# A change to a kernel

A Trainium2 kernel in Tile for eight cores. Each change is traced through the code before it is run; then its result is given, and at the end why.

## The inputs

From the reference program:

~~~python
D_MODEL = 1024
BATCH = 1
SEQ = 2048
DEPTH = 2
GRID_W = 64
CTX_LEN = 256
N_MIXERS = 3
NORM_EPS = 1e-6
A_WIDTH = 2 * D_MODEL
A_CHUNK = 128
A_GROUPS = 8
B_WIDTH = 2 * D_MODEL
B_WINDOWS = (2, 4, 8, 16)
B_GROUP_W = B_WIDTH // len(B_WINDOWS)
C_HEAD_DIM = 64
C_Q_HEADS = D_MODEL // C_HEAD_DIM
C_KV_HEADS = C_Q_HEADS // 4
C_GROUP = C_Q_HEADS // C_KV_HEADS
C_QW = C_Q_HEADS * C_HEAD_DIM
C_KVW = C_KV_HEADS * C_HEAD_DIM
C_WINDOW = 128
C_BLOCK = 128
ROPE_THETA = 10000.0
kernel_name = 'hybrid_gmlp_pool_swa_prefix_dit'
_first_inputs = setup_float32
_narrow_inputs = setup_float32
~~~

The reference program's inputs, by name, type and shape, before any split over the cores:

~~~text
x: bfloat16 [1, 2048, 1024]
c: bfloat16 [1, 1024]
ctx: bfloat16 [1, 256, 1024]
c_ctx: bfloat16 [1024]
ada_w: bfloat16 [2, 1024, 3072]
ada_b: bfloat16 [2, 3072]
norm_g: bfloat16 [2, 1024]
final_g: bfloat16 [1024]
gmlp_w_in: bfloat16 [1, 1024, 6144]
gmlp_vnorm_g: bfloat16 [1, 2048]
gmlp_vnorm_b: bfloat16 [1, 2048]
gmlp_w_s: bfloat16 [1, 8, 128, 128]
gmlp_b_s: bfloat16 [1, 8, 128]
gmlp_w_out: bfloat16 [1, 2048, 1024]
pool_w_in: bfloat16 [1, 1024, 4096]
pool_w_grp: bfloat16 [1, 4, 512, 512]
pool_scale: bfloat16 [1, 2048]
pool_w_out: bfloat16 [1, 2048, 1024]
attn_w_in: bfloat16 [0, 1024, 2560]
attn_sink: bfloat16 [0, 16]
attn_w_out: bfloat16 [0, 1024, 1024]
~~~

## The kernel

This version passes the check below.

~~~python
import ml_dtypes
import numpy as np
import concourse.bass as bass
import concourse.tile as tile
from concourse import mybir
from concourse.libnrt import ArmIdentity
from concourse.kernels.custom_comms.operand import get_peer_info
BF = mybir.dt.bfloat16
F32 = mybir.dt.float32
ACT = mybir.ActivationFunctionType
ALU = mybir.AluOpType
ENG = mybir.EngineType
ALL8 = ("core_a", "core_b", "hbm")
EPS = 1e-6
WINDOWS = (2, 4, 8, 16)
SEQ = 2048
RING = 7
T = 256
D = 1024
W2 = 2048
WARM = 30
def input_shard_spec():
    return {
        "x": (None, ALL8, None),
        "c": (None, ALL8),
        "ada_w": (None, ALL8, None),
    }
def _tables():
    tab = np.zeros((8, 128, 80), np.float32)
    for r in range(8):
        for g, w in enumerate(WINDOWS):
            for e in range(16):
                t = r * T + (e if e < 8 else T - 16 + e)
                cnt = min(t + w // 2, SEQ) - max(t - w // 2, 0)
                tab[r, :, g * 16 + e] = w / cnt
        for e in range(8):
            if r > 0:
                tab[r, 64 + (r - 1) * 8 + e, 64 + e] = 1.0
            if r < 7:
                tab[r, (r + 1) * 8 + e, 72 + e] = 1.0
    eye = np.eye(128, dtype=np.float32)
    s2 = np.array([[float(r % 16 == q) for q in range(16)] for r in range(128)], np.float32)
    return tab, np.concatenate([eye, s2], axis=1).astype(ml_dtypes.bfloat16)
def kernel(tc, ins, outs):
    nc = tc.nc
    out = outs[0]
    groups = [list(range(8))]
    edge_np, const_np = _tables()
    edge_dram = nc.inline_tensor(edge_np, name="edge_table")
    const_dram = nc.inline_tensor(const_np, name="const_table")
    pid = nc.partition_id()
    def after(inst, dep, why):
        tc.add_manual_dep(
            inst.ins, dep.ins.name,
            mybir.DependencyInfo(mybir.DependencyClass.Sync, mybir.DependencyReason.DATA), reason=why,
        )
    with (
        tc.sbuf_pool(name="const", bufs=1) as cp,
        tc.sbuf_pool(name="work", bufs=2) as sp,
        tc.sbuf_pool(name="wts", bufs=RING) as wp,
        tc.sbuf_pool(name="big", bufs=1) as vp,
        tc.psum_pool(name="psum", bufs=6) as pp,
        tc.psum_pool(name="psmall", bufs=2) as ps,
        tc.tile_pool(name="dram", bufs=1, space=bass.MemoryType.DRAM) as dp,
    ):
        c_col = cp.tile([128, 1], BF, name="c_col")
        nc.scalar.dma_start(c_col[:], ins["c"][:, :].rearrange("o p -> p o"), allow_slow_non_contiguous=True)
        ktab = cp.tile([128, 144], BF, name="ktab")
        eye_b = ktab[:, 0:128]
        s16 = ktab[:, 128:144]
        nc.scalar.dma_start(ktab[:], const_dram[:, :])
        ada0 = wp.tile([128, 2048], BF, name="ada0", tag="w")
        x_sb = cp.tile([128, 2, D], BF, name="x_sb", tag="XH")
        for c in range(2):
            nc.sync.dma_start(x_sb[:, c, :], ins["x"][0, c * 128 : (c + 1) * 128, :])
            nc.sync.dma_start(ada0[:, c * 1024 : (c + 1) * 1024], ins["ada_w"][0, :, c * 1024 : (c + 1) * 1024])
        wv = vp.tile([128, 4, 8, 512], BF, name="wv", tag="W4")
        def load_v(j, k0, kn, gate=None):
            src = ins["gmlp_w_in"][0][:, 2048 + j * 512 : 2048 + (j + 1) * 512].rearrange("(k p) n -> p k n", p=128)
            d = nc.sync.dma_start(wv[:, j, k0 : k0 + kn, :], src[:, k0 : k0 + kn, :])
            if gate is not None:
                after(d, gate, "behind an exchange")
        prow = cp.tile([112, 128], BF, name="prow")
        nc.sync.dma_start(prow[48:96, :], ins["ada_b"][:, :].rearrange("l (k p) -> (l k) p", p=128))
        nc.sync.dma_start(prow[0:16, :], ins["norm_g"][:, :].rearrange("l (k p) -> (l k) p", p=128))
        load_v(0, 0, 2)
        nc.sync.dma_start(prow[16:32, :], ins["gmlp_vnorm_g"][0].rearrange("(k p) -> k p", p=128))
        nc.sync.dma_start(prow[32:48, :], ins["pool_scale"][0].rearrange("(k p) -> k p", p=128))
        nc.sync.dma_start(prow[96:112, :], ins["gmlp_vnorm_b"][0].rearrange("(k p) -> k p", p=128))
        load_v(0, 2, 2)
        ones_b = cp.tile([128, 128], BF, name="ones_b")
        nc.vector.memset(ones_b[:], 1.0)
        condz = cp.tile([128, 256], BF, name="condz")
        nc.vector.memset(condz[:], 0.0)
        neg_half = cp.tile([128, 8], F32, name="neg_half")
        nc.vector.memset(neg_half[:], -0.5)
        warm = cp.tile([128, 1], F32, name="warm")
        nc.vector.memset(warm[:], 0.0)
        nc.scalar.activation(warm[:], warm[:], ACT.Gelu_apprx_tanh)
        def rsqrt_mean(dst, src, n, scale):
            nc.vector.tensor_scalar(dst, src, scale, EPS, ALU.mult, ALU.add)
            nc.gpsimd.tensor_tensor(dst, dst, neg_half[:, 0:n], ALU.pow)
        def wload(src, gate=None):
            t = wp.tile([128, 8, 512], BF, name="wchunk", tag="w")
            d = nc.sync.dma_start(t[:], src.rearrange("(k p) n -> p k n", p=128))
            if gate is not None:
                after(d, gate, "behind an exchange")
            return t
        def wload_rows(src, gate=None):
            t = wp.tile([128, 4, 1024], BF, name="wchunk_r", tag="w")
            d = nc.sync.dma_start(t[:], src.rearrange("(k p) n -> p k n", p=128))
            if gate is not None:
                after(d, gate, "behind an exchange")
            return t
        w_in = ins["gmlp_w_in"][0]
        gvt = cp.tile([128, 2, W2], BF, name="gvt", tag="YP")
        gv = [gvt[:, c, :] for c in range(2)]
        vst = [sp.tile([128, 4, 6], F32, name=f"vst{c}", tag=f"vst{c}", bufs=1) for c in range(2)]
        def v_out(j, c, pv):
            nc.scalar.activation(gv[c][:, j * 512 : (j + 1) * 512], pv[:], ACT.Gelu_apprx_tanh)
            nc.vector.bn_stats(vst[c][:, j, :], gv[c][:, j * 512 : (j + 1) * 512])
        wsT = cp.tile([128, 8, 128], BF, name="wsT")
        sbias = cp.tile([128, 16, 128], F32, name="sbias", tag="SB")
        def spatial_weights(wsr):
            for h in range(2):
                pw = pp.tile([128, 4, 128], F32, name="pw", tag="b")
                for g in range(4):
                    nc.tensor.matmul(pw[:, g, :], wsr[:, h * 4 + g, :], eye_b, start=True, stop=True)
                nc.scalar.copy(wsT[:, h * 4 : h * 4 + 4, :], pw[:])
        rsum = cp.tile([128, 8, 128], F32, name="rsum", tag="X1")
        def spatial_bias():
            for h in range(2):
                pr = ps.tile([128, 4, 128], F32, name="pr", tag="s")
                nc.tensor.matmul(pr[:].rearrange("p g q -> p (g q)"), ones_b[:], wsT[:, h * 4 : h * 4 + 4, :].rearrange("p g q -> p (g q)"), start=True, stop=True)
                nc.scalar.copy(rsum[:, h * 4 : h * 4 + 4, :], pr[:])
        def bias_cols(g, vnb, bs_bc):
            out_g = sbias[:, 2 * g : 2 * g + 2, :]
            nc.gpsimd.tensor_tensor(
                out_g, rsum[:, g, :].unsqueeze(1).broadcast_to([128, 2, 128]),
                vnb[:, 2 * g : 2 * g + 2].unsqueeze(2).broadcast_to([128, 2, 128]), ALU.mult,
            )
            nc.gpsimd.tensor_tensor(
                out_g, out_g, bs_bc[:, g * 128 : (g + 1) * 128].unsqueeze(1).broadcast_to([128, 2, 128]), ALU.add,
            )
        vhat = cp.tile([128, 2, W2], BF, name="vhat", tag="VY")
        with tc.manual_schedule(engines={ENG.PE, ENG.Activation, ENG.DVE}):
            pwarm = ps.tile([128, 128], F32, name="pwarm", tag="s")
            def keep_warm(n):
                for i in range(n):
                    nc.tensor.matmul(pwarm[:], ones_b[:], ones_b[:], start=True, stop=True)
            keep_warm(WARM)
            c_th = cp.tile([128, 1], F32, name="c_th")
            nc.scalar.activation(c_th[:], c_col[:], ACT.Tanh, scale=0.5)
            cond = cp.tile([128, 1], F32, name="cond")
            nc.vector.scalar_tensor_tensor(cond[:], c_th[:], 1.0, c_col[:], ALU.add, ALU.mult)
            nc.vector.tensor_scalar(condz[:, 0:256:17], ones_b[:, 0:16], cond[:], 0.5, ALU.mult, ALU.mult)
            all1 = cp.tile([128, 128], BF, name="all1")
            all2 = cp.tile([128, 256], BF, name="all2")
            ssq = cp.tile([128, 2, 2], F32, name="ssq")
            rstd0 = cp.tile([128, 2], F32, name="rstd0")
            junks = cp.tile([128, 2, D], BF, name="junks", tag="XA")
            idd = cp.tile([128, 2, 128], BF, name="idd")
            h0T = cp.tile([128, 8, T], BF, name="h0T", tag="HS")
            def squares(c):
                nc.scalar.activation(junks[:, c, 0:512], x_sb[:, c, 0:512], ACT.Square, accum_out=ssq[:, c, 0:1])
                nc.vector.scalar_tensor_tensor(
                    junks[:, c, 512:D], x_sb[:, c, 512:D], 1.0, x_sb[:, c, 512:D], ALU.mult, ALU.mult, accum_out=ssq[:, c, 1:2]
                )
                nc.vector.tensor_tensor(rstd0[:, c : c + 1], ssq[:, c, 0:1], ssq[:, c, 1:2], ALU.add)
                rsqrt_mean(rstd0[:, c : c + 1], rstd0[:, c : c + 1], 1, 1.0 / D)
            def transposes(tiles, c, right, feats=range(8)):
                for n in feats:
                    nc.tensor.matmul(tiles[n // 2][:, n % 2, c * 128 : (c + 1) * 128], x_sb[:, c, n * 128 : (n + 1) * 128], right, start=True, stop=True)
            pa = ps.tile([16, 128], F32, name="pa", tag="s")
            def ada_mm(q0):
                for q in range(q0, q0 + 8):
                    nc.tensor.matmul(pa[:], condz[:, q * 16 : (q + 1) * 16], ada0[:, q * 128 : (q + 1) * 128], start=(q == 0), stop=(q == 15))
            ada_mm(0)
            keep_warm(10)
            ada_mm(8)
            arow = cp.tile([16, 128], BF, name="arow")
            squares(0)
            squares(1)
            acopy = nc.scalar.copy(arow[:], pa[:])
            with tc.collective(replica_groups=groups, shared_outs=[all1[:], all2[:]], sems=1) as cc:
                inc = cc.remote_dma_broadcast_einops(all1[:], arow[:], remote_sem=cc.sems[0], repeat="R p f -> S (R p) f")
                cc.wait_inc(cc.sems[0], inc, acquire=[all1[:]])
            for k0 in (4, 6):
                load_v(0, k0, 2, acopy)
            for k0 in (0, 4):
                load_v(1, k0, 4, acopy)
            load_v(2, 0, 8, acopy)
            load_v(3, 0, 8, acopy)
            wsr = cp.tile([128, 8, 128], BF, name="wsr")
            after(nc.sync.dma_start(wsr[:], ins["gmlp_w_s"][0].rearrange("g p q -> p g q")), acopy, "behind an exchange")
            brow = cp.tile([16, 2, 128], BF, name="brow")
            b48 = ins["ada_b"][:, :].rearrange("l (k p) -> (l k) p", p=128)
            for h in range(2):
                after(nc.sync.dma_start(brow[:, h, :], b48[16 + h * 16 : 32 + h * 16, :]), acopy, "behind an exchange")
            bs_bc = cp.tile([128, 1024], BF, name="bs_bc")
            after(
                nc.sync.dma_start(bs_bc[:], ins["gmlp_b_s"][0].rearrange("(o g) p -> o (g p)", o=1).broadcast_to([128, 1024])),
                acopy, "behind an exchange",
            )
            for c in range(2):
                nc.vector.tensor_scalar(idd[:, c, :], eye_b, rstd0[:, c : c + 1], None, ALU.mult)
            par = cp.tile([128, 112], F32, name="par")
            vng = par[:, 16:32]
            psc = par[:, 32:48]
            vnb = par[:, 96:112]
            pxn = [pp.tile([128, 2, T], F32, name="pxn", tag="b") for m in range(4)]
            transposes(pxn, 0, idd[:, 0, :])
            pcol = ps.tile([128, 112], F32, name="pcol", tag="s")
            nc.tensor.matmul(pcol[:], prow[:], eye_b[0:112, 0:112], start=True, stop=True)
            nc.vector.tensor_copy(par[:], pcol[:])
            transposes(pxn, 1, idd[:, 1, :])
            pt = ps.tile([128, 16], F32, name="pt", tag="s")
            nc.tensor.matmul(pt[:], prow[:], eye_b[0:112, 48:64], start=True, stop=False)
            nc.tensor.matmul(pt[:], all1[:], s16, start=False, stop=True)
            ada_col = cp.tile([128, 48], F32, name="ada_col")
            gain = cp.tile([128, 2, 8], F32, name="gain")
            nc.vector.scalar_tensor_tensor(gain[:, 0, :], pt[:, 8:16], 1.0, par[:, 0:8], ALU.add, ALU.mult)
            nc.vector.tensor_copy(ada_col[:, 0:8], pt[:, 0:8])
            for n in range(8):
                if n // 2 % 2:
                    nc.scalar.activation(h0T[:, n, :], pxn[n // 2][:, n % 2, :], ACT.Identity, scale=gain[:, 0, n : n + 1], bias=ada_col[:, n : n + 1])
                elif n == 0:
                    for c in range(2):
                        cs = slice(c * 128, c * 128 + 128)
                        nc.vector.tensor_scalar(h0T[:, n, cs], pxn[0][:, 0, cs], gain[:, 0, 0:1], ada_col[:, 0:1], ALU.mult, ALU.add)
                else:
                    nc.vector.tensor_scalar(h0T[:, n, :], pxn[n // 2][:, n % 2, :], gain[:, 0, n : n + 1], ada_col[:, n : n + 1], ALU.mult, ALU.add)
            pv0 = [pp.tile([128, 512], F32, name="pv", tag="b") for c in range(2)]
            for k in (0, 1, 2, 4, 3, 5, 6, 7):
                for c in range(2):
                    nc.tensor.matmul(pv0[c][:], h0T[:, k, c * 128 : (c + 1) * 128], wv[:, 0, k, :], start=(k == 0), stop=(k == 7))
            for c in range(2):
                v_out(0, c, pv0[c])
            for j in range(1, 4):
                for c in range(2):
                    pv = pp.tile([128, 512], F32, name="pv", tag="b")
                    for k in range(8):
                        nc.tensor.matmul(pv[:], h0T[:, k, c * 128 : (c + 1) * 128], wv[:, j, k, :], start=(k == 0), stop=(k == 7))
                    v_out(j, c, pv)
                    if j == 3:
                        (lambda: spatial_weights(wsr), spatial_bias)[c]()
        for c in range(2):
            mv = sp.tile([128, 2], F32, name="mv", tag="mv", bufs=2)
            nc.vector.bn_aggr(mv[:], vst[c][:].rearrange("p a b -> p (a b)"))
            rv = sp.tile([128, 1], F32, name="rv", tag="rv", bufs=2)
            rsqrt_mean(rv[:], mv[:, 1:2], 1, 1.0)
            nc.vector.tensor_scalar(vhat[:, c, :], gv[c], mv[:, 0:1], rv[:], ALU.subtract, ALU.mult)
        for g in range(8):
            bias_cols(g, vnb, bs_bc)
        yT = cp.tile([128, 16, T], BF, name="yT", tag="YP")
        with tc.manual_schedule(engines={ENG.PE}):
            for j in range(4):
                wg = wload(w_in[:, 4096 + j * 512 : 4096 + (j + 1) * 512])
                wu = wload(w_in[:, j * 512 : (j + 1) * 512])
                if j == 1:
                    etab = cp.tile([128, 80], F32, name="etab")
                    nc.gpsimd.dma_start(etab[:], edge_dram[bass.ds(pid, 1), :, :].rearrange("o p f -> (o p) f"))
                    ada1 = wp.tile([128, 4096], BF, name="ada1", tag="w")
                    nc.sync.dma_start(ada1[:, 0:1024], ins["ada_w"][0, :, 2048:3072])
                    nc.sync.dma_start(ada1[:, 1024:4096], ins["ada_w"][1, :, :])
                if j == 2:
                    pa2 = ps.tile([128, 32], F32, name="pa2", tag="s")
                    for t in range(32):
                        nc.tensor.matmul(pa2[:, t : t + 1], ada1[:, t * 128 : (t + 1) * 128], condz[:, 0:1], start=True, stop=True)
                for i in range(2):
                    pg = pp.tile([128, 2, T], F32, name="pg", tag="b")
                    for half in range(2):
                        cs = (i * 2 + half) * 128
                        for k in range(8):
                            nc.tensor.matmul(pg[:, half, :], wg[:, k, cs : cs + 128], h0T[:, k, :], start=(k == 0), stop=(k == 7))
                    th = sp.tile([128, 2, T], BF, name="th", tag="th", bufs=3)
                    nc.scalar.activation(th[:], pg[:], ACT.Tanh, scale=0.5)
                    sg = sp.tile([128, 2, T], BF, name="sg", tag="sg", bufs=2)
                    nc.vector.scalar_tensor_tensor(sg[:], th[:], 1.0, pg[:], ALU.add, ALU.mult)
                    if j == 2 and i == 0:
                        acol2 = cp.tile([128, 32], BF, name="acol2")
                        nc.vector.tensor_copy(acol2[:], pa2[:])
                        pr2 = ps.tile([16, 256], F32, name="pr2", tag="s")
                        for h in range(2):
                            nc.tensor.matmul(pr2[:, h * 128 : (h + 1) * 128], acol2[:, h * 16 : (h + 1) * 16], eye_b, start=True, stop=True)
                        arow2 = cp.tile([16, 256], BF, name="arow2")
                        acopy2 = nc.vector.tensor_copy(arow2[:], pr2[:])
                        with tc.collective(replica_groups=groups, shared_outs=[all2[:]], sems=1) as cc:
                            inc = cc.remote_dma_broadcast_einops(all2[:], arow2[:], remote_sem=cc.sems[0], repeat="R p f -> S (R p) f")
                            cc.wait_inc(cc.sems[0], inc, acquire=[all2[:]])
                    if j == 2 and i == 1:
                        pt2 = ps.tile([128, 32], F32, name="pt2", tag="s")
                        prg = ps.tile([16, 2, 128], F32, name="prg", tag="s")
                        for h in range(2):
                            nc.tensor.matmul(prg[:, h, :], s16, all2[:, h * 128 : (h + 1) * 128], start=True, stop=True)
                        for h in range(2):
                            nc.tensor.matmul(pt2[:, h * 16 : (h + 1) * 16], all2[:, h * 128 : (h + 1) * 128], s16, start=True, stop=True)
                        grow = cp.tile([16, 2, 128], BF, name="grow")
                        gsum = cp.tile([16, 2, 128], F32, name="gsum")
                        nc.vector.tensor_tensor(gsum[:], prg[:], brow[:], ALU.add)
                        nc.vector.tensor_scalar(grow[:], gsum[:], 0.5, None, ALU.mult)
                    def mix():
                        pq = pp.tile([128, 2, 2, 128], F32, name="pq", tag="b")
                        tt = sp.tile([128, 2, 2, 128], BF, name="tt", tag="tt", bufs=2)
                        for half in range(2):
                            ct = j * 4 + i * 2 + half
                            for c in range(2):
                                nc.tensor.matmul(pq[:, half, c, :], vhat[:, c, ct * 128 : (ct + 1) * 128], wsT[:, ct // 2, :], start=True, stop=True)
                        for half in range(2):
                            ct = j * 4 + i * 2 + half
                            nc.vector.scalar_tensor_tensor(
                                tt[:, half], pq[:, half], vng[:, ct : ct + 1],
                                sbias[:, ct, :].unsqueeze(1).broadcast_to([128, 2, 128]), ALU.mult, ALU.add,
                            )
                        ug = sp.tile([128, 2, T], BF, name="ug", tag="ug", bufs=2)
                        nc.vector.tensor_tensor(ug[:], tt[:].rearrange("p h c t -> p h (c t)"), sg[:], ALU.mult)
                        return ug
                    def u_part():
                        pu = pp.tile([128, 2, T], F32, name="pu", tag="b")
                        for half in range(2):
                            cs = (i * 2 + half) * 128
                            for k in range(8):
                                nc.tensor.matmul(pu[:, half, :], wu[:, k, cs : cs + 128], h0T[:, k, :], start=(k == 0), stop=(k == 7))
                        gu = sp.tile([128, 2, T], BF, name="gu", tag="gu", bufs=2)
                        nc.scalar.activation(gu[:], pu[:], ACT.Gelu_apprx_tanh)
                        return gu
                    if j == 3 and i == 1:
                        ug = mix()
                        gu = u_part()
                    else:
                        gu = u_part()
                        ug = mix()
                    ct0 = j * 4 + i * 2
                    nc.vector.tensor_tensor(yT[:, ct0 : ct0 + 2, :], ug[:], gu[:], ALU.mult)
        nc.vector.tensor_tensor(ada_col[:, 16:48], pt2[:], par[:, 64:96], ALU.add)
        nc.vector.scalar_tensor_tensor(gain[:, 1, :], ada_col[:, 32:40], 1.0, par[:, 8:16], ALU.add, ALU.mult)
        shift1 = ada_col[:, 24:32]
        w_in1 = ins["pool_w_in"][0]
        wo = [
            wload(ins["gmlp_w_out"][0][kh * 1024 : (kh + 1) * 1024, nh * 512 : (nh + 1) * 512], acopy2) for nh in range(2) for kh in range(2)
        ]
        gdram = dp.tile([2, 1024], BF, name="gdram")
        nc.gpsimd.dma_start(gdram[0, :].rearrange("(k p) -> k p", p=128), grow[0:8, 0, :])
        nc.gpsimd.dma_start(gdram[1, :].rearrange("(k p) -> k p", p=128), grow[8:16, 1, :])
        gbc = cp.tile([128, 2, 1024], BF, name="gbc")
        nc.sync.dma_start(
            gbc[:].rearrange("p a b -> p (a b)"),
            gdram[:, :].rearrange("a b -> (a b)").rearrange("(o n) -> o n", o=1).broadcast_to([128, 2048]),
        )
        wpr = wp.tile([128, 2, W2], BF, name="wpr", tag="w")
        nc.gpsimd.dma_start(wpr[:, 0, :], ins["pool_w_in"][0, bass.ds(pid * 128, 128), 0:W2])
        weff_mine = wpr[:, 0, :]
        wgrp = []
        for h in range(2):
            t = wp.tile([128, 2, 4, 512], BF, name="wgrp", tag="w")
            nc.sync.dma_start(
                t[:].rearrange("p g k n -> p (g k) n"),
                ins["pool_w_grp"][0, h * 2 : h * 2 + 2].rearrange("g (k p) n -> p (g k) n", p=128),
            )
            wgrp += [t[:, 0], t[:, 1]]
        wg1 = [wload(w_in1[:, 2048 + j * 512 : 2048 + (j + 1) * 512]) for j in range(4)]
        edge = etab[:, 0:64].rearrange("p (a b) -> p a b", a=4)
        sel = cp.tile([128, 16], BF, name="sel")
        fg_bc = cp.tile([128, D], BF, name="fg_bc")
        nc.sync.dma_start(fg_bc[:], ins["final_g"][:].rearrange("(o n) -> o n", o=1).broadcast_to([128, D]))
        sqj = cp.tile([128, 2, D], BF, name="sqj", tag="HS")
        ss1 = cp.tile([128, 2, 4], F32, name="ss1")
        rst = cp.tile([128, 2, 4], F32, name="rst")
        idd1 = cp.tile([128, 2, 128], BF, name="idd1")
        hx = cp.tile([128, 8, 272], BF, name="hx")
        h1T = cp.tile([128, 8, T], BF, name="h1T", tag="XT1")
        hall = cp.tile([128, D], BF, name="hall")
        hss = cp.tile([128, 1], F32, name="hss")
        sg1 = cp.tile([128, 16, T], BF, name="sg1", tag="SB")
        weff = vp.tile([128, 8, W2], BF, name="weff", tag="W4")
        x1 = cp.tile([128, 2, D], BF, name="x1", tag="X1")
        y1T = cp.tile([128, 16, T], BF, name="y1T", tag="VY")
        gain1 = gain[:, 1, :]
        def out0_block(c, h, h0, hn):
            hs = slice(h0, h0 + hn)
            pf = pp.tile([128, hn], F32, name=f"po{h}", tag="b")
            for k in range(16):
                nc.tensor.matmul(
                    pf[:], yT[:, k, c * 128 : (c + 1) * 128], wo[h0 // 512 * 2 + k // 8][:, k % 8, h0 % 512 : h0 % 512 + hn],
                    start=(k == 0), stop=(k == 15),
                )
            t0 = sp.tile([128, hn], BF, name="t0", tag="t1", bufs=2)
            nc.vector.tensor_tensor(t0[:], pf[:], gbc[:, 0, hs], ALU.mult)
            nc.vector.tensor_tensor(x1[:, c, hs], t0[:], x_sb[:, c, hs], ALU.add)
            part = ss1[:, c, h : h + 1]
            if hn == 128:
                nc.vector.scalar_tensor_tensor(sqj[:, c, hs], x1[:, c, hs], 1.0 / D, x1[:, c, hs], ALU.mult, ALU.mult, accum_out=part)
            else:
                nc.scalar.activation(sqj[:, c, hs], x1[:, c, hs], ACT.Square, scale=1.0 / 32, accum_out=part)
        def norm_sum(c, h, last):
            prev = EPS if h == 0 else rst[:, c, h - 1 : h]
            nc.vector.tensor_scalar(rst[:, c, h : h + 1], ss1[:, c, h : h + 1], prev, None, ALU.add)
            if last:
                nc.gpsimd.tensor_tensor(rst[:, c, h : h + 1], rst[:, c, h : h + 1], neg_half[:, 0:1], ALU.pow)
        def norm_diag(c, h):
            nc.vector.tensor_scalar(idd1[:, c, :], eye_b, rst[:, c, h : h + 1], None, ALU.mult)
        def norm_transposes(c):
            tiles = [pp.tile([128, 4, 128], F32, name="pxm", tag="b") for m in range(2)]
            for n in range(8):
                nc.tensor.matmul(tiles[n % 2][:, n // 2, :], x1[:, c, n * 128 : (n + 1) * 128], idd1[:, c, :], start=True, stop=True)
            return tiles
        def norm_out(c, tiles, feats, shifted):
            for n in feats:
                src = tiles[n % 2][:, n // 2, :]
                g, b = gain1[:, n : n + 1], shift1[:, n : n + 1]
                if shifted:
                    dst = h1T[:, n, c * 128 : (c + 1) * 128]
                    if n % 2:
                        nc.scalar.activation(dst, src, ACT.Identity, scale=g, bias=b)
                    else:
                        nc.vector.tensor_scalar(dst, src, g, b, ALU.mult, ALU.add)
                else:
                    dst = hx[:, n, 8 + c * 128 : 136 + c * 128]
                    if n % 2:
                        nc.scalar.mul(dst, src, g)
                    else:
                        nc.vector.tensor_scalar(dst, src, g, None, ALU.mult)
        def transpose_rows(m):
            pwt = pp.tile([128, 4, 128], F32, name="pwt", tag="b")
            for i in range(4):
                nc.tensor.matmul(pwt[:, i, :], wpr[:, 0, (m * 4 + i) * 128 : (m * 4 + i + 1) * 128], eye_b, start=True, stop=True)
            nc.scalar.copy(wpr[:, 1, m * 512 : (m + 1) * 512], pwt[:].rearrange("p a b -> p (a b)"))
        def weff_mm(g):
            pwe = pp.tile([128, 512], F32, name="pwe", tag="b")
            for k in range(4):
                nc.tensor.matmul(pwe[:], wpr[:, 1, (g * 4 + k) * 128 : (g * 4 + k + 1) * 128], wgrp[g][:, k, :], start=(k == 0), stop=(k == 3))
            return pwe
        def weff_copy(g, pwe, act):
            dst = weff_mine[:, g * 512 : (g + 1) * 512]
            if act:
                return nc.scalar.activation(dst, pwe[:], ACT.Copy, scale=1.0 / WINDOWS[g])
            return nc.vector.tensor_scalar(dst, pwe[:], 1.0 / WINDOWS[g], None, ALU.mult)
        def gate_pair(dt):
            pg = pp.tile([128, 2, T], F32, name="pg1", tag="b")
            for half in range(2):
                d = dt + half
                for k in range(8):
                    nc.tensor.matmul(pg[:, half, :], wg1[d // 4][:, k, (d % 4) * 128 : (d % 4 + 1) * 128], h1T[:, k, :], start=(k == 0), stop=(k == 7))
            th = sp.tile([128, 2, T], BF, name="th1", tag="th", bufs=3)
            nc.scalar.activation(th[:], pg[:], ACT.Tanh, scale=0.5)
            nc.vector.scalar_tensor_tensor(sg1[:, dt : dt + 2, :], th[:], 1.0, pg[:], ALU.add, ALU.mult)
        pyp = cp.tile([128, 2, 8, T], BF, name="pyp", tag="YP")
        pooled = [
            pyp[:, 0], pyp[:, 1],
            cp.tile([128, 8, T], BF, name="pool2", tag="XA"),
            cp.tile([128, 8, T], BF, name="pool3", tag="HS"),
        ]
        sums = [[sp.tile([128, 4, 272], BF, name=f"s{lev}{b}", tag=f"s{lev % 2}{b}", bufs=1) for b in range(2)] for lev in range(4)]
        span = [(1, 272), (2, 271), (4, 269), (8, 265)]
        def window_sum(lev, b):
            lo, hi = span[lev]
            nxt = sums[lev][b]
            if lev == 0:
                cur = hx[:, b * 4 : b * 4 + 4, :]
                nc.vector.tensor_tensor(nxt[:, :, lo:hi], cur[:, :, lo - 1 : hi - 1], cur[:, :, lo:hi], ALU.add)
            else:
                cur, sh = sums[lev - 1][b], 1 << (lev - 1)
                nc.vector.tensor_tensor(nxt[:, :, lo:hi], cur[:, :, lo - sh : hi - sh], cur[:, :, lo + sh : hi + sh], ALU.add)
        def centre(g, b):
            cur = sums[g][b]
            hw = sp.tile([128, 4, T], BF, name="hw", tag="hw", bufs=3)
            nc.scalar.mul(hw[:], hx[:, b * 4 : b * 4 + 4, 8:264], float(WINDOWS[g]))
            dst = pooled[g][:, b * 4 : b * 4 + 4, :]
            nc.vector.tensor_tensor(dst, cur[:, :, 8:264], hw[:], ALU.subtract)
            se = sp.tile([128, 4, 2, 8], BF, name="se", tag="se", bufs=2)
            for e in range(2):
                nc.vector.tensor_tensor(
                    se[:, :, e, :], cur[:, :, 8 + e * 248 : 16 + e * 248],
                    edge[:, g, e * 8 : e * 8 + 8].unsqueeze(1).broadcast_to([128, 4, 8]), ALU.mult,
                )
            for e in range(2):
                nc.vector.tensor_tensor(dst[:, :, e * 248 : e * 248 + 8], se[:, :, e, :], hw[:, :, e * 248 : e * 248 + 8], ALU.subtract)
        def mix_tile(dt):
            pm = pp.tile([128, T], F32, name="pm", tag="b")
            for k in range(8):
                nc.tensor.matmul(pm[:], weff[:, k, dt * 128 : (dt + 1) * 128], pooled[dt // 4][:, k, :], start=(k == 0), stop=(k == 7))
            nc.vector.scalar_tensor_tensor(y1T[:, dt, :], pm[:], psc[:, dt : dt + 1], sg1[:, dt, :], ALU.mult, ALU.mult)
        with (
            tc.collective(replica_groups=groups, shared_outs=[hall[:], weff[:]], sems=3) as cc,
            tc.manual_schedule(engines={ENG.PE, ENG.Activation, ENG.DVE}),
        ):
            def send_rows(c):
                half = hall[c * 64 : c * 64 + 64, :]
                inc = cc.remote_dma_broadcast_einops(half, x1[c * 120 : c * 120 + 8, c, :], remote_sem=cc.sems[c], repeat="R p f -> S (R p) f")
                cc.wait_inc(cc.sems[c], inc, acquire=[half])
            out0_block(0, 0, 0, 512)
            nc.vector.tensor_copy(sel[:], etab[:, 64:80])
            norm_sum(0, 0, False)
            out0_block(1, 0, 0, 512)
            norm_sum(1, 0, False)
            transpose_rows(0)
            transpose_rows(1)
            out0_block(0, 1, 512, 512)
            send_rows(0)
            norm_sum(0, 1, True)
            transpose_rows(2)
            transpose_rows(3)
            out0_block(1, 1, 512, 256)
            norm_diag(0, 1)
            norm_sum(1, 1, False)
            out0_block(1, 2, 768, 128)
            norm_sum(1, 2, False)
            out0_block(1, 3, 896, 128)
            send_rows(1)
            norm_sum(1, 3, True)
            pwe0 = weff_mm(0)
            weff_copy(0, pwe0, True)
            px0 = norm_transposes(0)
            pwe1 = weff_mm(1)
            norm_out(0, px0, range(4), True)
            norm_diag(1, 3)
            norm_out(0, px0, range(4, 8), True)
            weff_copy(1, pwe1, True)
            pwe2 = weff_mm(2)
            px1 = norm_transposes(1)
            weff_copy(2, pwe2, True)
            norm_out(1, px1, range(8), True)
            pwe3 = weff_mm(3)
            wlast = weff_copy(3, pwe3, False)
            norm_out(0, px0, range(8), False)
            norm_out(1, px1, range(8), False)
            inc = cc.remote_dma_broadcast_einops(weff[:], weff_mine, remote_sem=cc.sems[2], repeat="R p f -> S p R f")
            cc.wait_inc(cc.sems[2], inc, acquire=[weff[:]])
            gate_pair(0)
            nc.scalar.activation(pyp[:, 1, 0:4, :].rearrange("p a b -> p (a b)"), hall[:], ACT.Square, accum_out=hss[:])
            rsqrt_mean(hss[:], hss[:], 1, 1.0 / D)
            nc.vector.tensor_scalar(hall[:], hall[:], hss[:], None, ALU.mult)
            gate_pair(2)
            gate_pair(4)
            phx = ps.tile([128, 8, 16], F32, name="phx", tag="s")
            for n in range(8):
                nc.tensor.matmul(phx[:, n, :], hall[:, n * 128 : (n + 1) * 128], sel[:], start=True, stop=True)
            for e in range(2):
                nc.vector.tensor_tensor(
                    hx[:, :, e * 264 : e * 264 + 8], phx[:, :, e * 8 : e * 8 + 8],
                    gain1.unsqueeze(2).broadcast_to([128, 8, 8]), ALU.mult,
                )
            window_sum(0, 0)
            window_sum(0, 1)
            gate_pair(6)
            centre(0, 0)
            gate_pair(8)
            centre(0, 1)
            gate_pair(10)
            window_sum(1, 0)
            window_sum(1, 1)
            gate_pair(12)
            centre(1, 0)
            gate_pair(14)
            centre(1, 1)
            for g in range(4):
                nxt = g + 2
                for i in range(4):
                    if nxt < 4:
                        if i < 2:
                            window_sum(nxt, i)
                        else:
                            centre(nxt, i - 2)
                    mix_tile(g * 4 + i)
        wo1 = [wload_rows(ins["pool_w_out"][0][g * 512 : (g + 1) * 512, :], wlast) for g in range(4)]
        node = [ArmIdentity(k, n=128) for k in range(128)]
        by_logical = {a.logical: a for a in node}
        gall = vp.tile([128, 2, 2, 4, D], BF, name="gall", tag="W4")
        gaths = [[gall[:, c, h] for h in range(2)] for c in range(2)]
        junk = cp.tile([128, D], BF, name="junk", tag="XH")
        with tc.collective(replica_groups=groups, shared_outs=[gall[:]], sems=14) as cc:
            for c in range(2):
                gath = gaths[c]
                osb = cp.tile([128, D], BF, name=f"osb{c}")
                x2 = sp.tile([128, D], BF, name="x2", tag="x2", bufs=1)
                xf = sp.tile([128, D], BF, name="xf", tag="xf", bufs=1)
                ss = sp.tile([128, 4], F32, name="ss", tag="ss", bufs=2)
                sst = sp.tile([128, 4], F32, name="sst", tag="sst", bufs=2)
                blocks = ((0, 512), (512, 512)) if c == 0 else ((0, 512), (512, 256), (768, 128), (896, 128))
                for h, (h0, hn) in enumerate(blocks):
                    hs = slice(h0, h0 + hn)
                    pf = pp.tile([128, hn], F32, name=f"pf{h}", tag="b")
                    for a in range(4):
                        for k in range(4):
                            nc.tensor.matmul(
                                pf[:], y1T[:, a * 4 + k, c * 128 : (c + 1) * 128], wo1[a][:, k, hs],
                                start=(a == 0 and k == 0), stop=(a == 3 and k == 3),
                            )
                    t1 = sp.tile([128, hn], BF, name="t1", tag="t1", bufs=2)
                    nc.vector.tensor_tensor(t1[:], pf[:], gbc[:, 1, hs], ALU.mult)
                    nc.vector.tensor_tensor(x2[:, hs], t1[:], x1[:, c, hs], ALU.add)
                    if h < len(blocks) - 1:
                        nc.scalar.activation(junk[:, hs], x2[:, hs], ACT.Square, scale=1.0 / 32, accum_out=ss[:, h : h + 1])
                    else:
                        nc.vector.scalar_tensor_tensor(
                            junk[:, hs], x2[:, hs], 1.0 / D, x2[:, hs], ALU.mult, ALU.mult, accum_out=ss[:, h : h + 1]
                        )
                        rs = sst[:, h : h + 1]
                        nc.vector.tensor_tensor(rs, ss[:, h : h + 1], sst[:, h - 1 : h], ALU.add)
                        nc.gpsimd.tensor_tensor(rs, rs, neg_half[:, 0:1], ALU.pow)
                    if h < len(blocks) - 1:
                        prev = EPS if h == 0 else sst[:, h - 1 : h]
                        nc.vector.tensor_scalar(sst[:, h : h + 1], ss[:, h : h + 1], prev, None, ALU.add)
                    nc.vector.tensor_tensor(xf[:, hs], x2[:, hs], fg_bc[:, hs], ALU.mult)
                nc.vector.tensor_scalar(osb[:], xf[:], rs, None, ALU.mult)
                for arm in tc.SwitchCoreId([ENG.Pool, ENG.SP, ENG.Activation], n=128):
                    rank = arm.logical % 8
                    if rank:
                        to = get_peer_info(arm.pa, by_logical[arm.logical - rank].pa)
                        cc.remote_dma(
                            gath[rank // 4][:, rank % 4, :], osb[:], remote_sem=cc.sems[c * 7 + rank - 1],
                            pid=to.peer_pid, routing_id=to.peer_routing_id, dma_engine_mask=to.peer_dma_mask,
                        )
                    else:
                        if c == 0:
                            cc.wait_entry_barrier(synchronizes=[])
                        nc.sync.dma_start(out[0, c * 128 : (c + 1) * 128, :], osb[:])
                        for r in range(1, 8):
                            n_inc = get_peer_info(by_logical[arm.logical + r].pa, arm.pa).peer_dma_mask.bit_count()
                            cc.wait_inc(cc.sems[c * 7 + r - 1], n_inc, acquire=[gath[r // 4][:, r % 4, :]])
                            row = r * T + c * 128
                            (nc.scalar if c and r % 2 == 0 else nc.sync).dma_start(out[0, row : row + 128, :], gath[r // 4][:, r % 4, :])
~~~

## The check

Each version is built for the chip and then run in the instruction-level simulator with its race detector on. The run must end, and the outputs must be finite and agree with the reference within bounds. A version can fail by a data race, a semaphore race, a deadlock, NaN or inf, wrong values, a read of memory that it has not written, or a refusal by the build. The simulator fills memory that was never written with NaN and refuses most reads of bytes that still belong to an earlier tile. Tile gives a tile its slot at its first write; tiles of one tag take their slots in the order in which the code first writes them, while other ready work may be reordered; a deadlock over slots is found when the kernel is built. The race detector takes semaphore waits and drains, with what follows from them, as order. Queue order serves between TensorE's matmuls and transposes, except in the row-tile case below; on another engine it does not order a compute instruction's write after an earlier compute instruction's read, whatever the distance. It also counts as data races, when nothing orders them, two engines on one PSUM bank and 32-partition quadrant, reads included; two matmuls from different row tiles of one tiling mode into one bank and quadrant; and two Pool instructions in which different Q7 cores both read or both write the same 16 partitions, the cores being counted from each operand's start partition. A wait on an engine's compute instruction covers its earlier compute instructions. Most reads of SBUF or PSUM bytes last written under another tensor's name are refused, padding included.

## Change 1, to the kernel above

~~~diff
--- before.py
+++ after.py
@@ -565,15 +565,21 @@
         wo1 = [wload_rows(ins["pool_w_out"][0][g * 512 : (g + 1) * 512, :], wlast) for g in range(4)]
         node = [ArmIdentity(k, n=128) for k in range(128)]
         by_logical = {a.logical: a for a in node}
-        gall = vp.tile([128, 2, 2, 4, D], BF, name="gall", tag="W4")
-        gaths = [[gall[:, c, h] for h in range(2)] for c in range(2)]
+        gall = vp.tile([128, 2, 7, D + 2], BF, name="gall", tag="W4")
         junk = cp.tile([128, D], BF, name="junk", tag="XH")
         with tc.collective(replica_groups=groups, shared_outs=[gall[:]], sems=14) as cc:
+            def send(arm, c, cols, src):
+                rank = arm.logical % 8
+                to = get_peer_info(arm.pa, by_logical[arm.logical - rank].pa)
+                cc.remote_dma(
+                    gall[:, c, rank - 1, cols], src, remote_sem=cc.sems[c * 7 + rank - 1],
+                    pid=to.peer_pid, routing_id=to.peer_routing_id, dma_engine_mask=to.peer_dma_mask,
+                )
             for c in range(2):
-                gath = gaths[c]
-                osb = cp.tile([128, D], BF, name=f"osb{c}")
+                osb = cp.tile([128, D + 2], BF, name=f"osb{c}")
+                rs = osb[:, D : D + 2].bitcast(F32)
                 x2 = sp.tile([128, D], BF, name="x2", tag="x2", bufs=1)
-                xf = sp.tile([128, D], BF, name="xf", tag="xf", bufs=1)
+                xf = cp.tile([128, D], BF, name=f"xf{c}", tag=("XT1", "XA")[c])
                 ss = sp.tile([128, 4], F32, name="ss", tag="ss", bufs=2)
                 sst = sp.tile([128, 4], F32, name="sst", tag="sst", bufs=2)
                 blocks = ((0, 512), (512, 512)) if c == 0 else ((0, 512), (512, 256), (768, 128), (896, 128))
@@ -589,34 +595,35 @@
                     t1 = sp.tile([128, hn], BF, name="t1", tag="t1", bufs=2)
                     nc.vector.tensor_tensor(t1[:], pf[:], gbc[:, 1, hs], ALU.mult)
                     nc.vector.tensor_tensor(x2[:, hs], t1[:], x1[:, c, hs], ALU.add)
-                    if h < len(blocks) - 1:
-                        nc.scalar.activation(junk[:, hs], x2[:, hs], ACT.Square, scale=1.0 / 32, accum_out=ss[:, h : h + 1])
-                    else:
-                        nc.vector.scalar_tensor_tensor(
-                            junk[:, hs], x2[:, hs], 1.0 / D, x2[:, hs], ALU.mult, ALU.mult, accum_out=ss[:, h : h + 1]
-                        )
-                        rs = sst[:, h : h + 1]
-                        nc.vector.tensor_tensor(rs, ss[:, h : h + 1], sst[:, h - 1 : h], ALU.add)
-                        nc.gpsimd.tensor_tensor(rs, rs, neg_half[:, 0:1], ALU.pow)
+                    nc.vector.scalar_tensor_tensor(
+                        junk[:, hs], x2[:, hs], 1.0 / D, x2[:, hs], ALU.mult, ALU.mult, accum_out=ss[:, h : h + 1]
+                    )
                     if h < len(blocks) - 1:
                         prev = EPS if h == 0 else sst[:, h - 1 : h]
                         nc.vector.tensor_scalar(sst[:, h : h + 1], ss[:, h : h + 1], prev, None, ALU.add)
+                    else:
+                        mean = sst[:, h : h + 1]
+                        nc.vector.tensor_tensor(mean, ss[:, h : h + 1], sst[:, h - 1 : h], ALU.add)
+                        nc.gpsimd.tensor_tensor(rs, mean, neg_half[:, 0:1], ALU.pow)
                     nc.vector.tensor_tensor(xf[:, hs], x2[:, hs], fg_bc[:, hs], ALU.mult)
-                nc.vector.tensor_scalar(osb[:], xf[:], rs, None, ALU.mult)
+                    if h == 0:
+                        for arm in tc.SwitchCoreId([ENG.Pool], n=128):
+                            if arm.logical % 8:
+                                send(arm, c, slice(0, 512), xf[:, 0:512])
+                            elif c == 0:
+                                cc.wait_entry_barrier(synchronizes=[])
+                for h in (1, 0):
+                    hs = slice(h * 512, h * 512 + 512)
+                    nc.vector.tensor_scalar(osb[:, hs], xf[:, hs], rs, None, ALU.mult)
                 for arm in tc.SwitchCoreId([ENG.Pool, ENG.SP, ENG.Activation], n=128):
-                    rank = arm.logical % 8
-                    if rank:
-                        to = get_peer_info(arm.pa, by_logical[arm.logical - rank].pa)
-                        cc.remote_dma(
-                            gath[rank // 4][:, rank % 4, :], osb[:], remote_sem=cc.sems[c * 7 + rank - 1],
-                            pid=to.peer_pid, routing_id=to.peer_routing_id, dma_engine_mask=to.peer_dma_mask,
-                        )
+                    if arm.logical % 8:
+                        send(arm, c, slice(512, D + 2), osb[:, 512 : D + 2])
                     else:
-                        if c == 0:
-                            cc.wait_entry_barrier(synchronizes=[])
-                        nc.sync.dma_start(out[0, c * 128 : (c + 1) * 128, :], osb[:])
+                        nc.sync.dma_start(out[0, c * 128 : (c + 1) * 128, :], osb[:, 0:D])
                         for r in range(1, 8):
-                            n_inc = get_peer_info(by_logical[arm.logical + r].pa, arm.pa).peer_dma_mask.bit_count()
-                            cc.wait_inc(cc.sems[c * 7 + r - 1], n_inc, acquire=[gath[r // 4][:, r % 4, :]])
+                            n_inc = 2 * get_peer_info(by_logical[arm.logical + r].pa, arm.pa).peer_dma_mask.bit_count()
+                            got = gall[:, c, r - 1, :]
+                            cc.wait_inc(cc.sems[c * 7 + r - 1], n_inc, acquire=[got])
+                            nc.scalar.mul(got[:, 0:512], got[:, 0:512], got[:, D : D + 2].bitcast(F32))
                             row = r * T + c * 128
-                            (nc.scalar if c and r % 2 == 0 else nc.sync).dma_start(out[0, row : row + 128, :], gath[r // 4][:, r % 4, :])
+                            nc.sync.dma_start(out[0, row : row + 128, :], got[:, 0:D])
~~~

### Trace

1. Hunks in diff order.
   - `gall` becomes `[128, 2, 7, D + 2]` in tag "W4"; `gaths` goes.
   - New `send(arm, c, cols, src)` writes `gall[:, c, rank - 1, cols]` and bumps `cc.sems[c * 7 + rank - 1]`.
   - `osb` grows to `D + 2`; `rs` is an F32 view of its last two columns. `xf` moves from pool `sp` to `cp`, tags "XT1" and "XA".
   - All squares move to VectorE; the last block's sum goes to `mean` and the power goes to `rs`.
   - After block h = 0, a Pool-only switch sends `xf[:, 0:512]`, or core 0 waits for the entry barrier.
   - `osb` is scaled in two halves; the second switch sends `osb[:, 512 : D + 2]`.
   - Core 0 waits for `2 *` the mask count, scales columns 0:512 on ScalarE, and stores from `nc.sync` only.

2. Size and indices of `gall`. One row is 1026 × 2 = 2052 bytes and there are 14 rows, so 28728 bytes per partition. `wv` in the same tag is 4·8·512·2 = 32768 bytes, so the slot holds it. Ranks 1 to 7 give index 0 to 6, and rank 0 never calls `send`. The index is in range at both ends.

3. Alignment of the F32 views. In `osb` the view starts at byte 2048. In `gall` it starts at (c·7 + r − 1)·2052 + 2048; both terms are multiples of 4, and the last is 13·2052 + 2048 = 28724, ending at 28728. The Trainium skill (SBUF) asks for a start at a multiple of the element size, so 4-byte access is legal at all fourteen places.

4. Are all bytes that core 0 reads written? For r = 1 the first send covers columns 0 to 511 and the second 512 to 1025, together 1026. The multiply reads 0:512 and 1024:1026, and the store reads 0:1024. Every byte arrives under the name `gall`. On the sender, `xf[:, 0:512]` is written by the h = 0 multiply (block (0, 512) for both c) before the switch. Columns 512:1024 of `osb` are written by the h = 1 pass, and 1024:1026 by the power on Pool. No hole remains.

5. Slots for `xf`. "XT1" held `h1T`, 8·256·2 = 4096 bytes, last read by the matmuls of `gate_pair(14)`. "XA" held `junks`, then `pool2`, last read by `mix_tile(8..11)`. Each `xf` needs 2048 bytes and is first written after `mix_tile(15)` has fed its own producer. These older tiles have no later accessor, so their release cannot depend on `xf`, and no slot cycle arises. Separate tags for c = 0 and c = 1 also mean the first send's source is never overwritten by the second pass.

6. Semaphores. Can core 0's wait be met by the wrong increments? Rank r posts exactly two transfers on `cc.sems[c * 7 + r - 1]`, each counted by the bits of its mask, and the wait asks for twice that. With a mask of 16 the two transfers add 32 in any interleaving, and the full 32 means both have finished. The Trainium skill (DMA) warns that two DMAs sharing a semaphore make a partial count meaningless; here no partial count is waited on. `acquire=[got]` spans the whole row. That closes by the total.

7. Entry barrier. Could an early send land in "W4" while core 0 still multiplies with `weff`? The send goes through the same collective with `shared_outs=[gall[:]]`, and its first remote write is still the sender's first send in that collective. The explicit wait for core 0 moves with it into the c = 0 Pool switch. A switch arm for core 0 at c = 1 is merely empty. How the barrier is bound to a slot's release is not printed, but nothing in the new position precedes the collective's entry.

8. Does the Pool wait close a cycle? On core 0 Pool stops until the peers have entered. The peers enter once their own `weff` readers have ended, which needs nothing from core 0's later power. Then each peer's Pool sends, and runs its own power. Core 0 later waits for r = 1 to 7 at c = 0 in the second switch; the peers reach that send from local data alone. The same holds at c = 1. No ring of waits appears.

9. Arithmetic. Originally `osb = xf * rs` in bf16 for all columns. Now columns 512:1024 are the same, and columns 0:512 carry bf16 `xf` and are multiplied on the root by the same F32 `rs`, rounded once to bf16. Core 0's own rows come from `osb[:, 0:D]`, both halves scaled. The sum of squares uses scale 1/D with accumulators; the previous ScalarE form used (1/32)² = 1/1024, which agrees. EPS enters at h = 0, and for c = 1 the sum chains through `sst` columns 0, 1, 2 into `mean` in column 3. Equal within rounding.

10. Operands. `nc.scalar.mul(got, got, F32 [128,1])` has the form that `norm_out` gives with `g`, and ScalarE takes a per-partition pointer scale. In place on one engine at identical addresses, it reads before it writes per element. The power on GpSimd has SBUF operands only. ScalarE is in the second switch's engine list; the first switch holds only the send and the barrier. Whether the barrier wait issues on Pool alone is not printed.

11. Orders around the new accesses. Outside manual schedules, dependencies are tracked by access: power → `osb` scaling through `rs`, both → second send, multiply → store. `junk` is now written by VectorE twice per c or more, and is never read. The removed ScalarE squares carried no other wait. `x2` with one buffer is released by its VectorE readers.

12. Does a bf16 transfer of an F32 pair matter? The low half of `rs` read as bf16 has an all-ones exponent for about one value in 256, so of 1792 sent rows about seven would look like NaN or inf. The transfer has equal dtypes and only moves bytes; the consumers use the F32 view, which is finite. A finiteness check on moved bf16 elements would object, but the printed check speaks of outputs, and columns 1024:1026 never reach `out`. This stays as a residual risk.

13. Weighing. No fault follows from the printed lines. The riskiest new access is the root's read of `got`, fed by two transfers on one semaphore; `n_inc = 2 * ...` with `acquire=[got]` closes it. The residue is the half-word NaN pattern of step 12. The forecast is a pass.

Verdict before the run: it passes the check (chance of passing: 66 in 100).

### Result

The version produced NaN or inf.

~~~text
concourse.bass_interp.WorkerFailure: Worker process crashed during simulation: 2 (exit code 1), 5 (exit code 1), 6 (exit code 1)
Worker 2 raised bass_rust.NonfiniteError: osb1_2292 has 1 nan elements, 0.0015199416342412452%
(The other workers' errors are in this exception's `raised`, and on stderr.)
~~~

## Trying a fix

Step 12 found this fault. One NaN at 0.00152% means 65792 elements, 128 × 514: the send of `osb[:, 512 : D + 2]`, which reads the F32 `rs` as two bf16 elements. The repair needs a scale that is finite in the transfer's own dtype: a bf16 value plus its bf16 remainder, added on core 0.

~~~diff
--- before.py
+++ after.py
@@ -577,6 +577,5 @@
                 )
             for c in range(2):
-                osb = cp.tile([128, D + 2], BF, name=f"osb{c}")
-                rs = osb[:, D : D + 2].bitcast(F32)
+                osb = cp.tile([128, D + 16], BF, name=f"osb{c}")
                 x2 = sp.tile([128, D], BF, name="x2", tag="x2", bufs=1)
                 xf = cp.tile([128, D], BF, name=f"xf{c}", tag=("XT1", "XA")[c])
@@ -603,7 +602,7 @@
                         nc.vector.tensor_scalar(sst[:, h : h + 1], ss[:, h : h + 1], prev, None, ALU.add)
                     else:
-                        mean = sst[:, h : h + 1]
-                        nc.vector.tensor_tensor(mean, ss[:, h : h + 1], sst[:, h - 1 : h], ALU.add)
-                        nc.gpsimd.tensor_tensor(rs, mean, neg_half[:, 0:1], ALU.pow)
+                        rs = sst[:, h : h + 1]
+                        nc.vector.tensor_tensor(rs, ss[:, h : h + 1], sst[:, h - 1 : h], ALU.add)
+                        nc.gpsimd.tensor_tensor(rs, rs, neg_half[:, 0:1], ALU.pow)
                     nc.vector.tensor_tensor(xf[:, hs], x2[:, hs], fg_bc[:, hs], ALU.mult)
                     if h == 0:
@@ -613,4 +612,6 @@
                             elif c == 0:
                                 cc.wait_entry_barrier(synchronizes=[])
+                nc.vector.tensor_copy(osb[:, D : D + 1], rs)
+                nc.vector.tensor_tensor(osb[:, D + 1 : D + 2], rs, osb[:, D : D + 1], ALU.subtract)
                 for h in (1, 0):
                     hs = slice(h * 512, h * 512 + 512)
@@ -625,5 +626,7 @@
                             got = gall[:, c, r - 1, :]
                             cc.wait_inc(cc.sems[c * 7 + r - 1], n_inc, acquire=[got])
-                            nc.scalar.mul(got[:, 0:512], got[:, 0:512], got[:, D : D + 2].bitcast(F32))
+                            scale = osb[:, D + 2 * r : D + 2 * r + 2].bitcast(F32)
+                            nc.gpsimd.tensor_tensor(scale, got[:, D : D + 1], got[:, D + 1 : D + 2], ALU.add)
+                            nc.scalar.mul(got[:, 0:512], got[:, 0:512], scale)
                             row = r * T + c * 128
                             nc.sync.dma_start(out[0, row : row + 128, :], got[:, 0:D])
~~~

Both sent scale columns are now ordinary finite bf16 values, and their sum keeps about 16 bits of `rs`. The sums for r = 1 to 7 fill columns 1026 to 1039 of `osb`, aligned to 4 bytes and outside the send and store. Pool is already in the arm's engine list and reads `got` after its count. The new risks are the Pool add inside the arm and a later fault in core 0's receive path, which the NaN may have hidden. Chance of passing: 80 in 100.

The patched version passed the check.

The run passed, which confirms the cause: columns 512 to 1023 of `osb` are computed as before, and only the scale's form changed. Every element that the send reads is now finite in its own dtype, in the simulator; no chip ran the patched version. Both sends stay. Given up are scale bits below about the sixteenth and some overlap: core 0's Pool adds wait for the peers' rows and can hold Pool work for c = 1 behind them.

## Why change 1 failed

A value must be finite in the dtype in which a `cc.remote_dma` send reads it, since the simulator tests the elements on the way. The rule is read from the message. Before the change the send carried only BF16 products, and the F32 power stayed in `sst`, which no transfer read.

On a chip the transfer only moves these bytes, and only the checker objects.

The trace in hindsight. Step 12 reached the cause and then let it go. It assumed that "the printed check speaks of outputs" and so left only "a residual risk". Nothing tested that limit: the printed check also lists "NaN or inf" as a failure without tying it to the outputs, and a remote send reads its source. Seven expected bad words over seven senders is about one per sender, so a clean run was unlikely (roughly e to the minus 7). The BF declaration of `osb`, the bitcast `rs` and the slice ending at `D + 2` showed it before the run.

Step 13 then ranked the root's read of `got` riskiest, though step 12 held the larger risk. The patched version keeps two transfers on one semaphore and passes.

Steps 6 and 8 speak of core 0 waiting in `cc.wait_inc`. By default that call only declares the count; the later multiply and store on `got` wait. Their conclusions are unaffected.

To carry over. When a change packs an F32 word into a BF16 tile, list every read of those columns in the BF16 dtype, sends included, and multiply the one-in-256 rate by the words sent. A finiteness check may test elements on the way and not only outputs.
